# A change to a kernel

A Trainium2 kernel in raw Bass. Each change is traced through the code before it is run; then its result is given, and at the end why.

## The inputs

From the reference program:

~~~python
D_MODEL = 1024
BATCH = 1
SEQ = 1024
DEPTH = 1
ATT_HEADS = 8
ATT_KV_HEADS = 2
ATT_HEAD_DIM = 64
ATT_WIDTH = ATT_HEADS * ATT_HEAD_DIM
WINDOW = 128
ATT_BLOCK = 128
N_BUCKETS = 32
MAX_DISTANCE = 128
ML_HEADS = 4
ML_DQK = 64
ML_DV = 128
ML_WIDTH = ML_HEADS * ML_DV
ML_CHUNK = 64
CONV_K = 4
D_MIX = ATT_WIDTH + ML_WIDTH
IN_SPLITS = [ATT_WIDTH, ATT_KV_HEADS * ATT_HEAD_DIM, ATT_KV_HEADS * ATT_HEAD_DIM,
             ML_HEADS * ML_DQK, ML_HEADS * ML_DQK, ML_WIDTH, ML_WIDTH, ML_HEADS, ML_HEADS]
N_IN = sum(IN_SPLITS)
SPLIT_POINTS = [int(v) for v in np.cumsum(IN_SPLITS)[:-1]]
N_GROUPS = 4
EXPERTS_PER_GROUP = 4
N_EXPERTS = N_GROUPS * EXPERTS_PER_GROUP
TOP_K = 2
D_FF_EXPERT = 512
EPS = 1e-6
kernel_name = "hymba_swa_mlstm_hier_moe"
_drawn_inputs = setup_inputs
def setup_inputs(seed: int = 0) -> dict:
    key = jax.random.key(seed)
    ks = jax.random.split(key, 20)
    f32 = jnp.float32
    nrm = lambda k, shape, s: jax.random.normal(k, shape, f32) * s
    gate_b = jnp.concatenate([
        nrm(ks[9], (DEPTH, ML_HEADS), 0.1),
        jnp.linspace(3.0, 6.0, ML_HEADS, dtype=f32)[None, :] + nrm(ks[10], (DEPTH, ML_HEADS), 0.1)], axis=-1)
    return {
        "x": nrm(ks[0], (BATCH, SEQ, D_MODEL), 1.0),
        "rel_bias": nrm(ks[1], (N_BUCKETS, ATT_HEADS), 0.5),
        "norm_mix_g": 1.0 + nrm(ks[2], (DEPTH, D_MODEL), 0.02),
        "w_in": nrm(ks[3], (DEPTH, D_MODEL, N_IN), D_MODEL ** -0.5),
        "q_norm_g": 1.0 + nrm(ks[4], (DEPTH, ATT_HEAD_DIM), 0.02),
        "k_norm_g": 1.0 + nrm(ks[5], (DEPTH, ATT_HEAD_DIM), 0.02),
        "attn_sink": nrm(ks[6], (DEPTH, ATT_HEADS), 0.5),
        "conv_w": nrm(ks[7], (DEPTH, CONV_K, 2 * ML_HEADS * ML_DQK), CONV_K ** -0.5),
        "conv_b": nrm(ks[8], (DEPTH, 2 * ML_HEADS * ML_DQK), 0.02),
        "gate_b": gate_b,
        "mlstm_norm_g": 1.0 + nrm(ks[11], (DEPTH, ML_WIDTH), 0.02),
        "w_out": nrm(ks[12], (DEPTH, D_MIX, D_MODEL), D_MIX ** -0.5),
        "norm_ffn_g": 1.0 + nrm(ks[13], (DEPTH, D_MODEL), 0.02),
        "w_router_group": nrm(ks[14], (DEPTH, D_MODEL, N_GROUPS), D_MODEL ** -0.5),
        "b_router_group": nrm(ks[15], (DEPTH, N_GROUPS), 0.01),
        "w_router_expert": nrm(ks[16], (DEPTH, D_MODEL, N_EXPERTS), D_MODEL ** -0.5),
        "b_router_expert": nrm(ks[17], (DEPTH, N_EXPERTS), 0.01),
        "w_gate": nrm(ks[18], (DEPTH, N_EXPERTS, D_MODEL, D_FF_EXPERT), D_MODEL ** -0.5),
        "w_up": nrm(jax.random.fold_in(ks[18], 1), (DEPTH, N_EXPERTS, D_MODEL, D_FF_EXPERT), D_MODEL ** -0.5),
        "w_down": nrm(ks[19], (DEPTH, N_EXPERTS, D_FF_EXPERT, D_MODEL), D_FF_EXPERT ** -0.5),
    }
def setup_inputs(seed=0):
    import zlib
    import numpy as np
    out = dict(_drawn_inputs(seed))
    spreads = {}
    factors = {'q_norm_g': 6.43,
     'k_norm_g': 6.996,
     'attn_sink': 64.0,
     'conv_b': 2.866,
     'mlstm_norm_g': 10.103,
     'b_router_group': 62.3,
     'b_router_expert': 14.593,
     'norm_ffn_g': 3.235}
    for name, (base, spread) in spreads.items():
        noise = np.random.default_rng([zlib.crc32(name.encode()), seed]).standard_normal(out[name].shape)
        drawn = base * np.exp(spread * noise) if base else spread * noise
        out[name] = __import__('jax').numpy.asarray(drawn.astype(out[name].dtype))
    for name, factor in factors.items():
        out[name] = (out[name] * factor).astype(out[name].dtype)
    return out
~~~

## The kernel

This version passes the check below. Parts that the changes do not touch are left out, as marked.

~~~python
import concourse.bass as bass
from concourse import mybir
from contextlib import ExitStack
def hymba_layer_program(nc, x, rel_bias, norm_mix_g, w_in, q_norm_g, k_norm_g, attn_sink, conv_w, conv_b,
                        gate_b, mlstm_norm_g, w_out, norm_ffn_g, w_router_group, b_router_group,
                        w_router_expert, b_router_expert, w_gate, w_up, w_down, bucket_onehot, out):
    F32 = mybir.dt.float32
    I32 = mybir.dt.int32
    U32 = mybir.dt.uint32
    F32R = mybir.dt.float32r
    ALU = mybir.AluOpType
    ACT = mybir.ActivationFunctionType
    AX = mybir.AxisListType.X
    P = 128
    S, D = x.shape[1], x.shape[2]
    TILES = S // P
    KC = D // P
# ... lines 18 to 20 left out
    AW = HEADS * HD
    KVW = KVH * HD
    MH = gate_b.shape[1] // 2
# ... lines 24 to 31 left out
    NG = w_router_group.shape[2]
    NE = w_router_expert.shape[2]
    EPG = NE // NG
    FF = w_gate.shape[3]
    FC = FF // P
    HALF = D // 2
    EPS = 1e-6
# ... lines 39 to 45 stand in the diff
    ctx = ExitStack()
    with ctx:
        def sb(name, shape, dt=F32):
            return ctx.enter_context(nc.sbuf_tensor(name, shape, dt))
        def pb(name):
            return ctx.enter_context(nc.psum_tensor(name, [P, 512], F32))
        def sems(names):
            return [ctx.enter_context(nc.semaphore(n)) for n in names.split()]
# ... lines 54 to 60 left out
        NRES = KVG + CH
        PIECES, PW = 3 * FC, 2 * FF
        OUTP = D // P
# ... lines 64 to 67 left out
        hnT = sb("hnT", [P, KC, P])
        h2T = hnT
        wres = sb("w_res", [P, KC * NRES])
        wi = wres[:, :].rearrange("p (k n) -> p k n", k=KC)
        overlaid = ExitStack()
        def sb1(name, shape):
            return overlaid.enter_context(nc.sbuf_tensor(name, shape, F32))
# ... lines 75 to 89 left out
        ident = sb("ident", [P, P])
# ... lines 91 to 109 left out
        warm = sb("warm", [1, 2])
# ... lines 111 to 140 left out
        darg = sb("darg", [P, MH, P])
# ... lines 142 to 157 left out
        desti = sb("desti", [P, TILES, 2], I32)
        xg = hn
        yb = lg[:, :, :].rearrange("p a b -> p (a b)")
        NI = MAXT + 2
# ... lines 162 to 167 stand in the diff
        slot = [*pieces_of(wres, 6), slot_b[:, 0:PW], junk, gffn[:, :], xin[:, 0, :], xin[:, 1, :], h2[:, :]]
        slot_in = [*pieces_of(bias[:, :, :].rearrange("p h k -> p (h k)"), 2), h2[:, :], junk] * 2 + [h2[:, :], junk] * 2
        slot_out = [*pieces_of(wres, 6), gmix[:, :], wres[:, 0:PW]]
        EARLY = TILES - 3
        ints = sb("ints", [P, TCOLS + TILES], I32)
        route_e = sb("route_e", [P, TILES * (NG + 1)])
        iota_f, iota_m = sb("iota_f", [P, TCOLS]), sb("iota_m", [P, NG])
        off_e = sb("off_e", [P, TILES + 1, NE])
        Mall = sqk[:, 0:TILES * NE]
        onesm = kvg[:, 0:P]
        strict = darg[:, 0, :]
        mh = q_sb
        slot_1h = [hn[:, i * P:(i + 1) * P] for i in range(6)]
# ... lines 181 to 187 stand in the diff
                                 "ld_bias st_brow st_h st_ffn st_table st_zero")
        LDX = [ld_x0, ld_x1]
        (pool_const, pe_brow, dve_brow, pe_bias, dve_bias) = sems("pool_const pe_brow dve_brow pe_bias dve_bias")
        (pe_qkT, pe_hnT, pe_s0, pe_s1, pe_kvg, pe_g, pe_pT0, pe_pT1, pe_q, pe_pv0, pe_o, pe_cin, pe_st,
         pe_vm, pe_h, pe_u, pe_om, pe_mixT, pe_y0, pe_y1, pe_h2T, pe_r) = sems(
            "pe_qkT pe_hnT pe_s0 pe_s1 pe_kvg pe_g pe_pT0 pe_pT1 pe_q pe_pv0 pe_o pe_cin pe_st "
            "pe_vm pe_h pe_u pe_om pe_mixT pe_y0 pe_y1 pe_h2T pe_r")
        (act_v, act_qT, act_ssx, act_ln, act_hnT, act_p0, act_g, act_kvg, act_pT0, act_D, act_p1, act_q,
         act_pT1, act_cin, act_vm, act_mixT, act_qk, act_om, act_ssh, act_h2T, act_ssn) = sems(
            "act_v act_qT act_ssx act_ln act_hnT act_p0 act_g act_kvg act_pT0 act_D act_p1 act_q "
            "act_pT1 act_cin act_vm act_mixT act_qk act_om act_ssh act_h2T act_ssn")
        (dve_kg, dve_az, dve_hn, dve_nm0, dve_L0, dve_L1, dve_nm1, dve_ca, dve_hnT, dve_gT, dve_darg, dve_qg,
         dve_pT0, dve_pT1, dve_kw, dve_att, dve_sd, dve_qkn, dve_C, dve_mix, dve_mixT, dve_h,
         dve_h0, dve_hn2, dve_h2T, dve_rl, dve_cy, dve_sqk, dve_hss) = sems(
            "dve_kg dve_az dve_hn dve_nm0 dve_L0 dve_L1 dve_nm1 dve_ca dve_hnT dve_gT dve_darg dve_qg "
            "dve_pT0 dve_pT1 dve_kw dve_att dve_sd dve_qkn dve_C dve_mix dve_mixT dve_h "
            "dve_h0 dve_hn2 dve_h2T dve_rl dve_cy dve_sqk dve_hss")
        (pool_wr, pe_rp, act_rp) = sems("pool_router_pad pe_router_parts act_router_parts")
        (pool_rx, pool_rqk, pool_rhm, pool_rh, dve_const, dve_den) = sems("pool_rx pool_rqk pool_rhm pool_rh dve_const dve_den")
# ... lines 207 to 213 stand in the diff
         dve_mh, dve_mx, dve_hT, dve_y, pool_rowg, dve_wt) = sems(
            "ld_rows ld_gathered st_y act_hi lo_ready_w pe_mx pe_gateup pe_hT pe_down act_silu act_mx act_hT act_y "
            "dve_mh dve_mx dve_hT dve_y pool_rowg dve_wt")
        block = ctx.enter_context(nc.Block())
# ... lines 218 to 222 left out
        def wait(eng, sem, value):
            if not (isinstance(value, int) and value <= 0):
                eng.wait_ge(sem, value)
        class Chain:
            def __init__(self, eng, sem):
                self.eng, self.sem, self.base, self.n, self.start = eng, sem, 0, 0, 0
# ... lines 229 to 231 left out
            def at(self, base):
                self.base, self.n = self.start + base, 0
            def __call__(self, ins):
                self.n += 1
                ins.then_inc(self.sem, 1)
                self.wait(self.sem, self.base + self.n)
        def tiles(eng, body, chain=None, per_tile=0):
            base = 0
            def one(t, u, main, nxt, ahead, at):
# ... lines 241 to 256 left out
        def tiles2(eng, body, chain=None, per_tile=0):
            if chain is not None:
                chain.begin_tiles()
            def one(t, u, first, last):
# ... lines 261 to 276 left out
        def _(sp):
# ... lines 278 to 360 left out
            def load_piece(e, i):
                ei = slice(e, e + 1) if isinstance(e, int) else bass.ds(e, 1)
                dst = slot[i]
                if i < 2 * FC:
                    j, w = i // 2, (wg, wu)[i % 2]
                    dst, src = dst.rearrange("p (k n) -> p k n", k=2), w[ei, :, 2 * j:2 * j + 2, :].rearrange(
# ... lines 367 to 369 left out
                sp.dma_start(dst, src).then_inc(ld_piece[i], 16)
# ... lines 371 to 398 left out
            sp.wait_ge(pe_h2T, TILES)
            sp.wait_ge(st_h2, 16 * TILES)
            load_piece(0, 11)
# ... lines 402 to 410 stand in the diff
            chain = Chain(pool, pool_chain)
            chain(pool.memset(ident[:, :], 0.0))
            chain(pool.affine_select(out=ident[:, :], in_=ident[:, :], compare_op=ALU.not_equal, fill=1.0,
# ... lines 414 to 438 left out
            pool.memset(rows[:, :, 1], 0.0).then_inc(pool_const, 1)
# ... lines 440 to 449 left out
            def pwait(sem, value):
                pool.wait_ge(sem, value)
# ... lines 452 to 458 left out
            def scatter_early():
                pool.wait_ge(st_tab, 16)
                pool.wait_ge(dve_pay, 1)
                for t in range(EARLY):
                    for c in range(2):
                        pool.indirect_dma_start(
                            out=table, out_offset=bass.IndirectOffsetOnAxis(
                                ap=desti[:, t, c:c + 1].bitcast(U32), axis=0),
                            in_=pay[:, t, c, :], in_offset=None).then_inc(st_rows, 16)
# ... lines 468 to 478 left out
            def body2(t, u, first, last):
# ... lines 480 to 482 left out
                    scatter_early()
            tiles2(pool, body2, chain, 1)
            def gather():
# ... lines 486 to 498 stand in the diff
            gather()
            pool.wait_ge(dve_rows, 2)
            pool.wait_ge(pe_mx, 1)
# ... lines 502 to 508 stand in the diff
                pwait(pe_mx, t + 2)
                gather()
                pwait(act_y, t + 1)
# ... lines 512 to 518 stand in the diff
                last = pool.value_load(tabi[0:1, LAST + e:LAST + e + 1] if isinstance(e, int) else
# ... lines 520 to 531 stand in the diff
        def _(act):
            chain = Chain(act, act_chain)
            def cp(dst, src):
                return act.activation(dst, src, ACT.Copy)
            def hn_high(t):
                act.wait_ge(act_hnT, t + 2)
                act.wait_ge(dve_hnT, t + 2)
                cp(mxh[:, :, :], hnT[:, :, :]).then_inc(act_hnh, 1)
            def in_high(i):
                act.wait_ge(ld_piece[i], 16)
                cp(whi[:, i * PW:(i + 1) * PW], slot_in[i]).then_inc(hi0, 1)
            def out_high(i):
                act.wait_ge(ld_piece[i], 32)
                act.wait_ge(pe_om, TILES)
                act.activation(whi[:, i * PW:(i + 1) * PW], slot_out[i], ACT.Copy,
                               scale=gml[:, i - AW // P:i - AW // P + 1] if i >= AW // P else 1.0).then_inc(hi0, 1)
            def mix_high(t, u):
                act.wait_ge(pe_mixT, t + 1)
                for b in range(2):
                    cp(MX[u][0][:, 4 * b:4 * b + 4, :].rearrange("p a b -> p (a b)"), TB[b][:, :]).then_inc(act_mixT, 1)
# ... lines 552 to 562 left out
            def body(t, u, main, nxt, ahead):
                v = 1 - u
                if nxt:
                    act.wait_ge(pe_hnT, t + 2)
                    wait(act, pe_om, t + 1)
                    cp(hnT[:, 0:4, :].rearrange("p a b -> p (a b)"), T0[:, :]).then_inc(act_hnT, 1)
# ... lines 569 to 655 left out
                if nxt:
                    act.wait_ge(pe_om, t + 2)
                    wait(act, dve_mix, t + 1)
                    act.activation(osg, J0[:, :], ACT.Sigmoid).then_inc(act_om, 1)
            tiles(act, body, chain, 1)
            def h2T_half(t):
                act.wait_ge(pe_h2T, t + 1)
                cp(h2T[:, 0:4, :].rearrange("p a b -> p (a b)"), S0[:, :]).then_inc(act_h2T, 1)
            def router_parts(t):
                act.wait_ge(pe_rp, t + 1)
                cp(rpart[:, :], X0[:, 0:P]).then_inc(act_rp, 1)
            def body2(t, u, first, last):
# ... lines 668 to 673 left out
                if not first and not last:
# ... lines 675 to 677 left out
                if last:
                    router_parts(t - 1)
            tiles2(act, body2)
# ... lines 681 to 710 stand in the diff
            for i in range(4):
                split_hi(0, i, None)
            h2T_half(TILES - 1)
            split_hi(0, 4, None)
            router_parts(TILES - 1)
            for i in range(5, 2 * FC):
                split_hi(0, i, None)
            route_exp(TILES - EARLY, 2)
            for i in range(2 * FC, PIECES):
# ... lines 720 to 725 stand in the diff
                split(0, 2)
                hidden_hi(t, 0)
                split(2, 3)
                silu(t, 1)
                split(3, 5)
# ... lines 731 to 738 stand in the diff
                last = act.value_load(tabi[0:1, LAST + e:LAST + e + 1] if isinstance(e, int) else
# ... lines 740 to 746 stand in the diff
                def split(a, b):
                    for i in range(a, b):
                        split_hi(e + 1, i, last)
                tile(last, split)
            tile(inner_tiles(NE - 1), lambda a, b: None)
        @block.tensor
        def _(pe):
            def transposes(src, dst):
# ... lines 755 to 758 left out
                ins.then_inc(dst, 1)
# ... lines 760 to 763 left out
            def project(bank, group, done, main):
                w_h, w_l = (w[:, group * FC * PW:(group + 1) * FC * PW].rearrange("p (k n) -> p k n", k=KC)
                            for w in (whi, wlo))
                for k in range(KC):
                    if not main and k % 2 == 0:
                        pe.wait_ge(lo0, group * FC + k // 2 + 1)
# ... lines 770 to 772 left out
            pe.matmul(X0[0:HEADS, 0:P], rbt[:, 0:HEADS], rbt[:, HEADS:], start=True, stop=True).then_inc(pe_brow, 1)
# ... lines 774 to 778 left out
            def project_out(t, u, half):
# ... lines 780 to 786 left out
                cols = slice(half * HALF, (half + 1) * HALF)
# ... lines 788 to 965 left out
            def late_slots():
                pe.wait_ge(dve_h, TILES)
                n = len(slot_1h)
                for i in range(n):
                    pe.wait_ge(dve_onehot, i + 1)
                    ins = pe.matmul(J1[:, 0:2 * TCOLS], slot_1h[i], col_1h[i], start=(i == 0), stop=(i == n - 1))
                ins.then_inc(pe_late, 1)
# ... lines 973 to 992 left out
            tiles2(pe, body2)
            h2_T(TILES - 1)
            router(TILES - 1)
# ... lines 996 to 1002 stand in the diff
            dn_hi, lo_b = (w[:, 2 * FC * PW:].rearrange("p (c n) -> p c n", c=FC)
                            for w in (whi, wlo))
# ... lines 1005 to 1010 stand in the diff
                if half == 0:
                    wait(pe, dve_hT, 2 * t)
                for c in range(2):
                    ins = pe.transpose((S0, X0)[half][:, c * P:(c + 1) * P],
                                       mh[:, half * HF + c * P:half * HF + (c + 1) * P], ident[:, :])
                ins.then_inc(pe_hT, 1)
            def tile(t, e):
                pe.wait_ge(dve_mx, 2 * t + 2)
                wait(pe, dve_mh, 2 * t)
                for half, bank in enumerate((J0, J1)):
                    cols = slice(half * HF, (half + 1) * HF)
                    for k in range(KC):
                        if half == 0 and k % 2 == 0:
                            for i in (k, k + 1):
                                pe.wait_ge(*lo_ready(e, i))
                        ins = three(bank[:, :], mxh[:, k, :], mxl[:, k, :], gu_hi[:, :, k, cols], lo_a[:, :, k, cols],
                                    k == 0, k == KC - 1)
                        if half == 1 and k % 2 == 1:
                            ins.then_inc(pe_gup, 1)
                        if half == 1 and k == KC - 3:
                            hidden_T(t, 0)
                    if half == 0:
                        ins.then_inc(pe_gup, 1)
                rows_T(t + 1)
                wait(pe, act_y, t)
                wait(pe, dve_y, t)
                for c in range(FC):
                    if c == 1:
                        hidden_T(t, 1)
                    if c % 2 == 0:
                        pe.wait_ge(dve_hT, 2 * t + c // 2 + 1)
                    pe.wait_ge(*lo_ready(e, 2 * FC + c))
                    for half, b in enumerate((S1, O0)):
                        cols = slice(half * HALF, (half + 1) * HALF)
# ... lines 1045 to 1056 stand in the diff
        def _(dve):
            chain = Chain(dve, dve_chain)
            dve.wait_ge(pool_const, 6)
            dve.wait_ge(pe_brow, 1)
            dve.tensor_copy(brow[:, P:2 * P], X0[0:HEADS, 0:P]).then_inc(dve_brow, 1)
            dve.wait_ge(ld_gn, 16)
            chain(dve.tensor_scalar(gmix[:, :], gmix[:, :], float(D) ** 0.5, None, ALU.mult))
# ... lines 1064 to 1071 left out
            new = Space([vm[:, :, :].rearrange("p a b -> p (a b)"), qk[:, :, :].rearrange("p a b -> p (a b)"),
                         hnT[:, :, :].rearrange("p a b -> p (a b)")])
            def tt(out_, a, b, op):
                chain(dve.tensor_tensor(out_, a, b, op))
            def route_constants():
                ids, late_ids = new(TILES), new(TILES - EARLY)
                chain(dve.tensor_copy(iota_f[:, :], ints[:, 0:TCOLS]))
                chain(dve.tensor_scalar(iota_m[:, :], iota_f[:, 0:NG], -1.0e4, None, ALU.add))
                chain(dve.tensor_scalar(strict, tri[:, :], -0.5, None, ALU.is_gt))
                dve.tensor_tensor(strict, strict, ident[:, :], ALU.subtract)
                dve.memset(onesm, 1.0)
                dve.memset(off_e[:, :], 0.0)
                chain(dve.tensor_copy(ids, ints[:, TCOLS:]))
# ... lines 1085 to 1091 stand in the diff
                def bc(self, v, w):
                    return v.unsqueeze(2).to_broadcast([P, self.T, w])
                def first_max(self, vals, w):
                    T_ = self.T
                    mx, idx = new(T_), new(T_)
                    chain(dve.tensor_reduce(mx, vals, AX, ALU.max))
                    oh = new(T_ * w).rearrange("p (t n) -> p t n", n=w)
# ... lines 1099 to 1104 left out
                def groups(self):
                    a, b, T_ = self.a, self.b, self.T
# ... lines 1107 to 1118 left out
                def masks(self):
                    T_ = self.T
                    oh2, m2 = self.first_max(self.e2, EPG)
                    dve.tensor_tensor(route_e[:, T_ * NG:T_ * (NG + 1)], m2, self.m1, ALU.subtract).then_inc(dve_exps, 1)
# ... lines 1123 to 1129 left out
                def weights(self):
                    a, b, T_ = self.a, self.b, self.T
# ... lines 1132 to 1139 left out
                def slots(self):
                    a, b, T_ = self.a, self.b, self.T
# ... lines 1142 to 1162 left out
                def onehots(self, late_ids):
                    T_ = self.T
# ... lines 1165 to 1168 left out
                    for t in range(T_):
                        for c in range(2):
                            i = 2 * t + c
                            col = self.col[:, t, c:c + 1]
# ... lines 1173 to 1187 left out
            def in_low(i):
                dve.wait_ge(hi0, i + 1)
                at = slice(i * PW, (i + 1) * PW)
                dve.tensor_tensor(wlo[:, at], slot_in[i], whi[:, at].bitcast(F32), ALU.subtract).then_inc(lo0, 1)
            def out_low(i):
                dve.wait_ge(hi0, PIECES + i + 1)
                at = slice(i * PW, (i + 1) * PW)
# ... lines 1195 to 1370 left out
            def h2T_half(t):
                dve.wait_ge(pe_h2T, t + 1)
                dve.tensor_copy(h2T[:, 4:8, :].rearrange("p a b -> p (a b)"), S1[:, :]).then_inc(dve_h2T, 1)
# ... lines 1374 to 1378 left out
            early, late = Route(0, EARLY, 1), Route(EARLY, TILES, 2)
            def body2(t, u, first, last):
# ... lines 1381 to 1384 left out
                dve.tensor_tensor(xin[:, u, 0:HALF], J0[:, :], xin[:, u, 0:HALF], ALU.add).then_inc(dve_h0, 1)
                if not first:
                    h2T_half(t - 1)
# ... lines 1388 to 1394 stand in the diff
                    early.weights()
                    early.slots()
                    early.payload()
                dve.wait_ge(pe_y1, t + 1)
                dve.tensor_tensor(xin[:, u, HALF:], J1[:, :], xin[:, u, HALF:], ALU.add).then_inc(dve_h, 1)
# ... lines 1400 to 1410 left out
            def split_lo(e, i):
                dve.wait_ge(act_hi, e * PIECES + (i + 1))
                at = slice(order(i) * PW, order(i) * PW + PW)
                dve.tensor_tensor(wlo[:, at], slot[i], whi[:, at].bitcast(F32),
                                  ALU.subtract).then_inc(lo_ready(e, i)[0], 1)
# ... lines 1416 to 1421 left out
            for i in range(1, 3):
                split_lo(0, i)
            router_logits(TILES - 1)
            late.groups()
            late.masks()
# ... lines 1427 to 1467 stand in the diff
            def hidden(t, half):
                cols = slice(half * HF, (half + 1) * HF)
                dve.wait_ge(act_silu, 2 * t + half + 1)
                wait(dve, pe_hT, 2 * t)
                dve.tensor_tensor(mh[:, cols], sg[:, cols], (J0, J1)[half][:, HF:], ALU.mult).then_inc(dve_mh, 1)
            def rows_lo(t):
                for b in range(2):
                    dve.wait_ge(act_mx, 2 * t + b + 1)
                    at = slice(4 * b, 4 * b + 4)
                    dve.tensor_tensor(mxl[:, at, :].rearrange("p a b -> p (a b)"), TB[b][:, :],
                                      mxh[:, at, :].bitcast(F32).rearrange("p a b -> p (a b)"), ALU.subtract).then_inc(dve_mx, 1)
            def hidden_lo(t, half):
                dve.wait_ge(act_hT, 2 * t + half + 1)
                at = slice(2 * half, 2 * half + 2)
# ... lines 1482 to 1497 stand in the diff
                split(1, 2)
                hidden(t, 1)
                split(2, 3)
                hidden_lo(t, 1)
                rows_lo(t + 1)
                split(3, 2 * FC)
                weigh(t)
                split(2 * FC, PIECES)
            def inner_tiles(e):
                first = dve.value_load(tabi[0:1, FIRST + e:FIRST + e + 1] if isinstance(e, int) else
                                       tabi[0:1, bass.ds(e + FIRST, 1)], min_val=0, max_val=MAXT - 1)
                last = dve.value_load(tabi[0:1, LAST + e:LAST + e + 1] if isinstance(e, int) else
# ... lines 1510 to 1520 stand in the diff
            dve.wait_ge(dve_tab, 1)
            dve.wait_ge(dve_cols, 1)
            with dve.Fori(0, NE - 1) as e:
                last = inner_tiles(e)
                def split(a, b):
                    for i in range(a, b):
                        split_lo(e + 1, i)
# ... lines 1528 to 1561 left out
~~~

## The check

Each version is built for the chip and then run in the instruction-level simulator with its race detector on. The run must end, and the outputs must be finite and agree with the reference within bounds. A version can fail by a data race, a semaphore race, a deadlock, NaN or inf, wrong values, a read of memory that it has not written, or a refusal by the build. The simulator fills memory that was never written with NaN and refuses most reads of bytes that still belong to an earlier tile.

## Change 1, to the kernel above

~~~diff
--- before.py
+++ after.py
@@ -39,7 +39,9 @@
     NEG = -1.0e30
     NBK = rel_bias.shape[0]
     RLEN = 3 * P
-    MAXT = 2 * S // P + NE
+    HP = P // 2
+    HT = S // HP
+    MAXT = NE + (2 * S - 2 * P) // HP
     TCOLS = NE * S // P + 2
     OUTR = S + P
     x2 = x.rearrange("b s d -> (b s) d")
@@ -162,6 +164,13 @@
         FIRST, LAST, ROWS = 0, NE, 2 * NE
         tabi = sb("tabi", [1, 2 * NE + NI], I32)
         rows = sb("rows", [P, TCOLS, 2])
+        lists = hnT[:, :, :].rearrange("p a b -> p (a b)")[:, KC * P - 4 * TCOLS:].rearrange("p (a c) -> p a c", c=2)
+        whole, lower, upper = (lists[:, 0:NE * HT, :].rearrange("p (n c) w -> p n c w", c=2),
+                               *(lists[q * HP:(q + 1) * HP, 0:NE * HT, :].rearrange("p (e c h) w -> p e c h w", e=NE, h=2)
+                                 for q in range(2)))
+        order_t = sb("tile_order", [P, 1])
+        raw_rows = sb("rows_raw", [P, KC, HP])
+        raw_hidden = darg[:, 1:3, :]
         row_g, row_s = sb("row_g", [P, 1], I32), sb("row_s", [P, 1], I32)
         wt_t = sb("wt_t", [P, 2], F32)
         pieces_of = lambda b, n: [b[:, i * PW:(i + 1) * PW] for i in range(n)]
@@ -181,7 +190,9 @@
         col_1h = [*(lg[:, :, :].rearrange("p a b -> p (a b)")[:, i * 2 * TCOLS:(i + 1) * 2 * TCOLS] for i in range(3)),
                   *(cin[:, :, :].rearrange("p a b -> p (a b)")[:, i * 2 * TCOLS:(i + 1) * 2 * TCOLS] for i in range(2)),
                   q_sb[:, 0:2 * TCOLS]]
-        T0, T1, J0, J1, S0, S1, O0, X0 = [pb(f"bank_{n}") for n in "t0 t1 j0 j1 s0 s1 o0 x0".split()]
+        bank_t = ctx.enter_context(nc.psum_tensor("bank_t", [P, 2 * 512], F32))
+        T0, T1 = (bank_t[:, b * 512:(b + 1) * 512] for b in range(2))
+        J0, J1, S0, S1, O0, X0 = [pb(f"bank_{n}") for n in "j0 j1 s0 s1 o0 x0".split()]
         TB = [T0, T1]
         (ld_xn, ld_x0, ld_x1, ld_gn, ld_gf, ld_mix, st_mix, ld_w0, ld_w2, ld_wr, ld_c, ld_rb, ld_bias, st_brow, st_h, st_h2,
          st_tab, st_zero) = sems("ld_xnorm ld_x0 ld_x1 ld_gain ld_gain_ffn ld_mix st_mix ld_wkvg ld_wconv ld_wrouter ld_consts ld_relbias "
@@ -207,7 +218,8 @@
         (dve_chain, act_chain, pool_chain) = sems("dve_chain act_chain pool_chain")
         (dve_M, pe_pos, dve_pay, st_rows, dve_tab, dve_exps, act_exps) = sems(
             "dve_masks pe_positions dve_payload st_rows dve_tables dve_exponents act_exponentials")
-        (dve_onehot, pe_late, dve_rows, dve_cols) = sems("dve_onehots pe_late_slots dve_rows dve_columns")
+        (dve_onehot, pe_late, dve_rows, dve_cols, dve_lists, act_raw) = sems(
+            "dve_onehots pe_late_slots dve_rows dve_columns dve_lists act_raw_rows")
         (hi0, lo0, act_hnh, dve_hnl) = sems("hi_proj lo_proj act_hn_high dve_hn_low")
         ld_piece = sems(" ".join(f"ld_piece{j}" for j in range(PIECES)))
         (ld_rows, ld_g, st_y, act_hi, lo_ready_w, pe_mx, pe_gup, pe_hT, pe_dnp, act_silu, act_mx, act_hT, act_y,
@@ -402,9 +414,14 @@
             sp.wait_ge(st_rows, 16 * 2 * EARLY)
             sp.dma_start(rows[:, :, :], table_v).then_inc(ld_rows, 16)
             sp.wait_ge(pe_mx, 1)
+            sp.wait_ge(dve_tab, 1)
             with sp.Fori(1, NE) as e:
+                full = sp.value_load(tabi[0:1, bass.ds(e + (LAST - 1), 1)], min_val=0, max_val=MAXT - 1)
+                used_gu = [sp.snap(full * (FC + 1) + (j + 1)) for j in range(FC)]
+                used_dn = [sp.snap(full * FC + (c + 1)) for c in range(FC)]
                 for i in range(PIECES):
                     sp.wait_ge(*lo_ready(e - 1, i))
+                    sp.wait_ge(*((pe_gup, used_gu[i // 2]) if i < 2 * FC else (pe_dnp, used_dn[i - 2 * FC])))
                     load_piece(e, i)
         @block.gpsimd
         def _(pool):
@@ -486,13 +503,13 @@
                 pool.indirect_dma_start(
                     out=xg[:, :], out_offset=None, in_=ffn_in,
                     in_offset=bass.IndirectOffsetOnAxis(ap=row_g[:, 0:1].bitcast(U32), axis=0)).then_inc(ld_g, 16)
-            def scatter_add():
+            def scatter_add(n):
                 pool.indirect_dma_start(
-                    out=out, out_offset=bass.IndirectOffsetOnAxis(ap=row_s[:, 0:1].bitcast(U32), axis=0),
-                    in_=yb[:, :], in_offset=None, compute_op=ALU.add).then_inc(st_y, 16)
+                    out=out, out_offset=bass.IndirectOffsetOnAxis(ap=row_s[0:n, 0:1].bitcast(U32), axis=0),
+                    in_=yb[0:n, :], in_offset=None, compute_op=ALU.add).then_inc(st_y, 16)
             def pick(dst, t):
-                col = pool.value_load(tabi[0:1, bass.ds(t + ROWS, 1)], min_val=0, max_val=TCOLS - 1)
-                pool.tensor_copy(dst[:, :], rows[:, bass.ds(col, 1), 0:1].rearrange(
+                col = pool.value_load(tabi[0:1, bass.ds(t + ROWS, 1)], min_val=0, max_val=2 * TCOLS - 1)
+                pool.tensor_copy(dst[:, :], lists[:, bass.ds(col, 1), 0:1].rearrange(
                     "p a c -> p (a c)")).then_inc(pool_rowg, 1)
             pool.wait_ge(st_h2, 16 * TILES)
             pool.wait_ge(dve_rows, 1)
@@ -502,7 +519,8 @@
             gather()
             pool.wait_ge(st_h, 16 * TILES)
             pool.wait_ge(dve_tab, 1)
-            def tile(t):
+            pool.wait_ge(dve_lists, 4)
+            def tile(t, n):
                 pwait(ld_g, 16 * t + 32)
                 pick(row_g, t + 2)
                 pwait(pool_rowg, 2 * t + 1)
@@ -512,7 +530,7 @@
                 pwait(dve_y, t + 1)
                 pick(row_s, t)
                 pwait(pool_rowg, 2 * t + 2)
-                scatter_add()
+                scatter_add(n)
             def inner_tiles(e):
                 first = pool.value_load(tabi[0:1, FIRST + e:FIRST + e + 1] if isinstance(e, int) else
                                         tabi[0:1, bass.ds(e + FIRST, 1)], min_val=0, max_val=MAXT - 1)
@@ -520,12 +538,12 @@
                                        tabi[0:1, bass.ds(e + LAST, 1)], min_val=0, max_val=MAXT - 1)
                 with pool.If(first < last):
                     with pool.Fori(first, last) as t:
-                        tile(t)
+                        tile(t, HP)
                 return last
             with pool.Fori(0, NE - 1) as e:
-                tile(inner_tiles(e))
+                tile(inner_tiles(e), P)
             end = inner_tiles(NE - 1)
-            tile(end)
+            tile(end, P)
             pwait(st_y, 16 * end + 16)
             pwait(ld_g, 16 * end + 48)
         @block.scalar
@@ -681,30 +699,37 @@
             sg = cy[:, :, :].rearrange("p a b -> p (a b)")
             HF = FF // 2
             def silu(t, half):
-                act.wait_ge(pe_gup, (FC + 1) * t + (1 if half == 0 else FC + 1))
+                act.wait_ge(pe_gup, (FC + 1) * (t + 1) + (1 if half == 0 else FC + 1))
                 wait(act, dve_mh, 2 * t)
                 act.activation(sg[:, half * HF:(half + 1) * HF], (J0, J1)[half][:, 0:HF], ACT.Silu).then_inc(act_silu, 1)
             def rows_hi(t):
                 act.wait_ge(pe_mx, t + 1)
                 if not (isinstance(t, int) and t == 0):
-                    act.wait_ge(pe_gup, (FC + 1) * t)
+                    act.wait_ge(pe_gup, (FC + 1) * (t + 1))
                 for b in range(2):
                     cp(mxh[:, 4 * b:4 * b + 4, :].rearrange("p a b -> p (a b)"), TB[b][:, :]).then_inc(act_mx, 1)
+            def rows_raw(t):
+                cp(raw_rows[:, :, :], bank_t[:, :].rearrange("p (k n) -> p k n", k=KC)[:, :, 0:HP]).then_inc(act_raw, 1)
             def hidden_hi(t, half):
                 act.wait_ge(pe_hT, 2 * t + half + 1)
-                wait(act, pe_dnp, FC * t)
+                wait(act, pe_dnp, FC * (t + 1))
                 cp(mhh[:, 2 * half:2 * half + 2, :].rearrange("p a b -> p (a b)"),
                    (S0, X0)[half][:, 0:HF]).then_inc(act_hT, 1)
             def weigh(t):
-                act.wait_ge(pe_dnp, FC * (t + 1))
+                act.wait_ge(pe_dnp, FC * (t + 2))
                 act.wait_ge(dve_wt, t + 1)
                 act.wait_ge(st_y, 16 * t)
                 act.activation(yb[:, 0:HALF], S1[:, :], ACT.Copy, scale=wt_t[:, 0:1]).then_inc(act_y, 1)
+            def weigh_half(t):
+                act.wait_ge(pe_dnp, FC * (t + 2))
+                act.wait_ge(dve_wt, t + 1)
+                act.wait_ge(st_y, 16 * t)
+                act.activation(yb[0:HP, HALF:], S1[HP:, :], ACT.Copy, scale=wt_t[HP:, 0:1]).then_inc(act_y, 1)
             def split_hi(e, i, last):
                 act.wait_ge(ld_piece[i], e * 16 + (48 if i < OUTP else 32))
                 if last is not None:
                     sem, n = split_free(i)
-                    act.wait_ge(sem, last * (FC + 1) + n + 1 if i < 2 * FC else last * FC + n)
+                    act.wait_ge(sem, last * (FC + 1) + n + FC + 2 if i < 2 * FC else last * FC + n + FC)
                 at = order(i) * PW
                 cp(whi[:, at:at + PW], slot[i]).then_inc(act_hi, 1)
             act.wait_ge(pe_y1, TILES)
@@ -720,6 +745,7 @@
                 split_hi(0, i, None)
             act.wait_ge(dve_tab, 1)
             rows_hi(0)
+            rows_raw(0)
             def tile(t, split):
                 act.activation(warm[:, 0:1], warm[:, 1:2], ACT.Silu)
                 silu(t, 0)
@@ -731,8 +757,21 @@
                 hidden_hi(t, 1)
                 rows_hi(t + 1)
                 split(5, 2 * FC)
+                rows_raw(t + 1)
                 weigh(t)
                 split(2 * FC, PIECES)
+            def half_tile(t):
+                act.activation(warm[:, 0:1], warm[:, 1:2], ACT.Silu)
+                act.wait_ge(pe_gup, (FC + 1) * (t + 2))
+                wait(act, dve_mh, 2 * t)
+                act.activation(sg[:, 0:HF], J0[:, 0:HF], ACT.Silu).then_inc(act_silu, 2)
+                act.wait_ge(pe_hT, 2 * t + 2)
+                wait(act, pe_dnp, FC * (t + 1))
+                cp(raw_hidden.rearrange("p a b -> p (a b)"), S0[:, 0:HF])\
+                    .then_inc(act_hT, 2)
+                rows_hi(t + 1)
+                rows_raw(t + 1)
+                weigh_half(t)
             def inner_tiles(e):
                 first = act.value_load(tabi[0:1, FIRST + e:FIRST + e + 1] if isinstance(e, int) else
                                        tabi[0:1, bass.ds(e + FIRST, 1)], min_val=0, max_val=MAXT - 1)
@@ -740,7 +779,7 @@
                                       tabi[0:1, bass.ds(e + LAST, 1)], min_val=0, max_val=MAXT - 1)
                 with act.If(first < last):
                     with act.Fori(first, last) as t:
-                        tile(t, lambda a, b: None)
+                        half_tile(t)
                 return last
             with act.Fori(0, NE - 1) as e:
                 last = inner_tiles(e)
@@ -996,7 +1035,6 @@
             router_sum(TILES - 1)
             positions(TILES - EARLY, 2)
             late_slots()
-            pe.wait_ge(dve_tab, 1)
             HF = FF // 2
             gu_hi, lo_a = (w[:, 0:2 * FC * PW].rearrange("p (g k n) -> p g k n", g=2, k=KC)
                             for w in (whi, wlo))
@@ -1005,6 +1043,7 @@
             def rows_T(t):
                 pe.wait_ge(ld_g, 16 * (t + 1))
                 wait(pe, dve_mx, 2 * t)
+                wait(pe, act_raw, t)
                 transposes(xg, pe_mx)
             def hidden_T(t, half):
                 pe.wait_ge(dve_mh, 2 * t + half + 1)
@@ -1045,12 +1084,58 @@
                         ins = three(b[:, :], mhh[:, c, :], mhl[:, c, :], dn_hi[:, c, cols], lo_b[:, c, cols],
                                     c == 0, c == FC - 1)
                     ins.then_inc(pe_dnp, 1)
+            raw_gu = [[slot[2 * j + i].rearrange("p (k n) -> p k n", k=2) for i in range(2)] for j in range(FC)]
+            raw_both = [wres[:, 2 * j * PW:2 * (j + 1) * PW].rearrange("p (g k n) -> p g k n", g=2, k=2) for j in range(3)]
+            def half_tile(t, e):
+                pe.wait_ge(act_raw, t + 1)
+                wait(pe, dve_mh, 2 * t)
+                for k in range(KC):
+                    j, kk = k // 2, k % 2
+                    if kk == 0:
+                        for i in (k, k + 1):
+                            pe.wait_ge(ld_piece[i], e * 16 + (48 if i < OUTP else 32))
+                    for side in range(2):
+                        cols, out_ = slice(side * HF, (side + 1) * HF), J0[side * HP:(side + 1) * HP, :]
+                        if j < 3:
+                            ins = pe.matmul(out_, raw_rows[:, k, :], raw_both[j][:, :, kk, cols], start=(k == 0), stop=False,
+                                            skip_group_check=True)
+                    if j == 3:
+                        for g in range(2):
+                            for side in range(2):
+                                ins = pe.matmul(J0[side * HP:(side + 1) * HP, g * HF:(g + 1) * HF], raw_rows[:, k, :],
+                                                raw_gu[j][g][:, kk, side * HF:(side + 1) * HF], start=False,
+                                                stop=(k == KC - 1), skip_group_check=True)
+                    if kk == 1:
+                        ins.then_inc(pe_gup, 1 if j < 3 else 2)
+                rows_T(t + 1)
+                wait(pe, act_y, t)
+                wait(pe, dve_y, t)
+                pe.wait_ge(dve_mh, 2 * t + 2)
+                for c in range(2):
+                    ins = pe.transpose(S0[:, c * P:(c + 1) * P], mh[:, c * P:(c + 1) * P], ident[:, :])
+                ins.then_inc(pe_hT, 2)
+                pe.wait_ge(act_hT, 2 * t + 2)
+                for c in range(FC):
+                    pe.wait_ge(ld_piece[2 * FC + c], e * 16 + 32)
+                    for side in range(2):
+                        ins = pe.matmul(S1[side * HP:(side + 1) * HP, :], raw_hidden[:, c % 2, c // 2 * HP:(c // 2 + 1) * HP],
+                                        slot[2 * FC + c][:, side * HALF:(side + 1) * HALF], start=(c == 0), stop=(c == FC - 1))
+                    ins.then_inc(pe_dnp, 1)
             def expert(e):
                 first = pe.value_load(tabi[0:1, bass.ds(e + FIRST, 1)], min_val=0, max_val=MAXT - 1)
                 last = pe.value_load(tabi[0:1, bass.ds(e + LAST, 1)], min_val=0, max_val=MAXT - 1)
-                with pe.Fori(first, last + 1) as t:
-                    tile(t, e)
+                with pe.If(first < last):
+                    with pe.Fori(first, last) as t:
+                        half_tile(t, e)
+                tile(last, e)
+            def tile_order():
+                pe.wait_ge(dve_lists, 1)
+                pe.transpose(X0[0:1, 0:P], order_t[:, :], ident[:, :]).then_inc(pe_late, 1)
+            tile_order()
+            pe.sem_inc(pe_gup, FC + 1)
+            pe.sem_inc(pe_dnp, FC)
             rows_T(0)
+            pe.wait_ge(dve_tab, 1)
             with pe.Fori(0, NE) as e:
                 expert(e)
         @block.vector
@@ -1085,7 +1170,7 @@
                 for c in range(2):
                     dve.tensor_copy(pay[:, :, c, 0], ids)
                 chain(dve.tensor_scalar(late_ids, ids[:, EARLY:], -float(S), None, ALU.add))
-                return late_ids
+                return late_ids, ids
             class Route:
                 def __init__(self, a, b, n):
                     self.a, self.b, self.n, self.T = a, b, n, b - a
@@ -1388,7 +1473,7 @@
                 if not last:
                     mix_low(t + 1, 1 - u)
                 if prep:
-                    late.ids = route_constants()
+                    late.ids, late.tiles = route_constants()
                 if mid:
                     early.groups()
                 if last:
@@ -1427,41 +1512,60 @@
             late.weights()
             late.slots()
             late.onehots(late.ids)
+            cnt = off_e[:, TILES, :]
+            NH = HT - 2
+            thr, more = new(NH), new(NE * NH).rearrange("p (e k) -> p e k", e=NE)
+            te, cum = new(NE), new(NE)
+            chain(dve.tensor_scalar(thr, iota_f[:, 0:NH], float(HP), float(P), ALU.mult, ALU.add))
+            tt(more, cnt.unsqueeze(2).to_broadcast([P, NE, NH]), thr.unsqueeze(1).to_broadcast([P, NE, NH]), ALU.is_gt)
+            chain(dve.tensor_reduce(te, more, AX, ALU.add))
+            chain(dve.tensor_scalar(te, te, 1.0, None, ALU.add))
             dve.wait_ge(ld_rows, 16)
             dve.wait_ge(pe_late, 1)
+            dve.wait_ge(pe_h2T, TILES)
             chain(dve.tensor_tensor(rows[:, :, :], rows[:, :, :], J1[:, 0:2 * TCOLS].rearrange("p (c a) -> p a c", c=2),
                                     ALU.add))
-            dve.tensor_copy(row_g[:, :], rows[:, 0, 0:1]).then_inc(dve_rows, 1)
+            extra = new(1)
+            tt(extra, rows[:, 1, 0:1], rows[:, 0, 0:1], ALU.subtract)
+            dve.scalar_tensor_tensor(row_g[:, :], extra, more[:, 0, 0:1], rows[:, 0, 0:1], ALU.mult, ALU.add)\
+                .then_inc(dve_rows, 1)
+            ones_e = new(NE)
+            chain(dve.memset(ones_e, 1.0))
+            chain(dve.tensor_tensor_scan(cum, ones_e, te, 0.0, ALU.mult, ALU.add))
             one = slice(0, 1)
-            T_ = TILES
-            cnt = off_e[one, T_, :]
-            cmp = new(NE * (T_ - 1))[one, :].rearrange("p (e k) -> p e k", e=NE)
-            thr = new(T_ - 1)[one, :]
-            chain(dve.tensor_scalar(thr, iota_f[one, 1:T_], float(P), None, ALU.mult))
-            tt(cmp, cnt.unsqueeze(2).to_broadcast([1, NE, T_ - 1]), thr.unsqueeze(1).to_broadcast([1, NE, T_ - 1]),
-               ALU.is_gt)
-            te, cum = new(NE)[one, :], new(NE)[one, :]
-            chain(dve.tensor_reduce(te, cmp, AX, ALU.add))
-            chain(dve.tensor_scalar(te, te, 1.0, None, ALU.add))
-            on = new(NE)[one, :]
-            chain(dve.memset(on, 1.0))
-            chain(dve.tensor_tensor_scan(cum, on, te, 0.0, ALU.mult, ALU.add))
-            chain(dve.tensor_tensor(tabi[:, FIRST:FIRST + NE], cum, te, ALU.subtract))
-            dve.tensor_scalar(tabi[:, LAST:LAST + NE], cum, -1.0, None, ALU.add).then_inc(dve_tab, 1)
+            chain(dve.tensor_tensor(tabi[:, FIRST:FIRST + NE], cum[one, :], te[one, :], ALU.subtract))
+            dve.tensor_scalar(tabi[:, LAST:LAST + NE], cum[one, :], -1.0, None, ALU.add).then_inc(dve_tab, 1)
+            def order_of_tiles():
+                t_ = late.tiles[:, 0:1]
+                past, past_rows, ends = new(NE), new(NE), new(NE)
+                n_past, n_rows, n_end, at = new(1), new(1), new(1), new(1)
+                chain(dve.tensor_scalar(past, cum, t_, None, ALU.is_le))
+                chain(dve.tensor_reduce(n_past, past, AX, ALU.add))
+                tt(past_rows, past, te, ALU.mult)
+                chain(dve.tensor_reduce(n_rows, past_rows, AX, ALU.add))
+                chain(dve.tensor_scalar(ends, cum, t_, 1.0, ALU.subtract, ALU.is_equal))
+                chain(dve.tensor_reduce(n_end, ends, AX, ALU.add))
+                tt(at, t_, n_rows, ALU.subtract)
+                chain(dve.tensor_scalar(at, at, 2.0, None, ALU.add))
+                chain(dve.scalar_tensor_tensor(n_end, n_end, at, at, ALU.mult, ALU.subtract))
+                chain(dve.scalar_tensor_tensor(at, n_past, float(HT), n_end, ALU.mult, ALU.subtract))
+                dve.tensor_scalar(order_t[:, :], at, float(2 * TCOLS - 1), None, ALU.min).then_inc(dve_lists, 1)
+            order_of_tiles()
+            def list_columns():
+                chain(dve.tensor_copy(lists[:, 0::2, :], rows[:, :, :]))
+                top = rows[0:HP, 0:NE * (HT // 2), :].rearrange("p (e c) w -> p e c w", e=NE)
+                low = rows[HP:, 0:NE * (HT // 2), :].rearrange("p (e c) w -> p e c w", e=NE)
+                dve.tensor_copy(upper[:, :, 1:, 0, :], top[:, :, 1:, :]).then_inc(dve_lists, 1)
+                dve.tensor_copy(upper[:, :, :, 1, :], low).then_inc(dve_lists, 1)
+                dve.tensor_copy(lower[:, :, :, 1, :], low).then_inc(dve_lists, 1)
             def columns():
-                big = new(NI * NE)[one, :].rearrange("p (t e) -> p t e", e=NE)
-                skip, col = new(NE)[one, :], new(NI)[one, :]
-                chain(dve.tensor_scalar(skip, te, -1.0, float(S // P), ALU.mult, ALU.add))
-                tt(big, cum.unsqueeze(1).to_broadcast([1, NI, NE]),
-                   iota_f[one, 0:NI].unsqueeze(2).to_broadcast([1, NI, NE]), ALU.is_le)
-                tt(big, big, skip.unsqueeze(1).to_broadcast([1, NI, NE]), ALU.mult)
-                chain(dve.tensor_reduce(col, big, AX, ALU.add))
-                tt(col, col, iota_f[one, 0:NI], ALU.add)
-                dve.tensor_scalar(tabi[:, ROWS:ROWS + NI], col, float(TCOLS - 1), None, ALU.min).then_inc(dve_cols, 1)
+                dve.wait_ge(pe_late, 2)
+                dve.tensor_copy(tabi[:, ROWS:ROWS + NI], X0[0:1, 0:NI]).then_inc(dve_cols, 1)
                 dve.wait_ge(dve_cols, 1)
+                dve.wait_ge(dve_lists, 4)
                 dve.wait_ge(ld_g, 16)
-                at = dve.value_load(tabi[0:1, ROWS + 1:ROWS + 2], min_val=0, max_val=TCOLS - 1)
-                dve.tensor_copy(row_g[:, :], rows[:, bass.ds(at, 1), 0:1].rearrange("p a c -> p (a c)"))\
+                at = dve.value_load(tabi[0:1, ROWS + 1:ROWS + 2], min_val=0, max_val=2 * TCOLS - 1)
+                dve.tensor_copy(row_g[:, :], lists[:, bass.ds(at, 1), 0:1].rearrange("p a c -> p (a c)"))\
                     .then_inc(dve_rows, 1)
             sg = cy[:, :, :].rearrange("p a b -> p (a b)")
             HF = FF // 2
@@ -1482,16 +1586,32 @@
                 dve.tensor_tensor(mhl[:, at, :].rearrange("p a b -> p (a b)"), (S0, X0)[half][:, 0:HF],
                                   mhh[:, at, :].bitcast(F32).rearrange("p a b -> p (a b)"), ALU.subtract).then_inc(dve_hT, 1)
             def weigh(t):
-                dve.wait_ge(pe_dnp, FC * (t + 1))
+                dve.wait_ge(pe_dnp, FC * (t + 2))
                 dve.wait_ge(dve_wt, t + 1)
                 dve.wait_ge(st_y, 16 * t)
                 dve.tensor_scalar(yb[:, HALF:], O0[:, :], wt_t[:, 0:1], None, ALU.mult).then_inc(dve_y, 1)
+            def pick_weights(t):
+                col = dve.value_load(tabi[0:1, bass.ds(t + ROWS, 1)], min_val=0, max_val=2 * TCOLS - 1)
+                dve.tensor_copy(wt_t[:, 0:1], lists[:, bass.ds(col, 1), 1:2].rearrange("p a c -> p (a c)"))\
+                    .then_inc(dve_wt, 1)
+            def half_tile(t):
+                wait(dve, act_y, t)
+                wait(dve, dve_y, t)
+                pick_weights(t)
+                dve.wait_ge(act_silu, 2 * t + 2)
+                wait(dve, pe_hT, 2 * t)
+                dve.tensor_tensor(mh[:, 0:HF], sg[:, 0:HF], J0[:, HF:], ALU.mult).then_inc(dve_mh, 2)
+                dve.wait_ge(act_hT, 2 * t + 2)
+                dve.sem_inc(dve_hT, 2)
+                rows_lo(t + 1)
+                dve.wait_ge(pe_dnp, FC * (t + 2))
+                dve.wait_ge(dve_wt, t + 1)
+                dve.wait_ge(st_y, 16 * t)
+                dve.tensor_scalar(yb[0:HP, 0:HALF], S1[0:HP, :], wt_t[0:HP, 0:1], None, ALU.mult).then_inc(dve_y, 1)
             def tile(t, split):
                 wait(dve, act_y, t)
                 wait(dve, dve_y, t)
-                col = dve.value_load(tabi[0:1, bass.ds(t + ROWS, 1)], min_val=0, max_val=TCOLS - 1)
-                dve.tensor_copy(wt_t[:, 0:1], rows[:, bass.ds(col, 1), 1:2].rearrange("p a c -> p (a c)")
-                                .bitcast(F32)).then_inc(dve_wt, 1)
+                pick_weights(t)
                 hidden(t, 0)
                 split(0, 1)
                 hidden_lo(t, 0)
@@ -1510,11 +1630,14 @@
                                       tabi[0:1, bass.ds(e + LAST, 1)], min_val=0, max_val=MAXT - 1)
                 with dve.If(first < last):
                     with dve.Fori(first, last) as t:
-                        tile(t, lambda a, b: None)
+                        half_tile(t)
                 return last
-            for i in range(3, 2 * FC):
+            for i in range(3, 6):
                 split_lo(0, i)
             rows_lo(0)
+            for i in range(6, 2 * FC):
+                split_lo(0, i)
+            list_columns()
             columns()
             for i in range(2 * FC, PIECES):
                 split_lo(0, i)
~~~

### Trace

1. Hunks in order.
- Constants: HP=64, HT=16, MAXT=16+(2048-256)//64=44 (was 32), NI=46, TCOLS=130.
- New views and tensors: `lists` (tail of hnT), `whole`/`lower`/`upper`, `order_t`, `raw_rows` [128,8,64], `raw_hidden` = darg[:,1:3].
- T0/T1 become halves of one two-bank `bank_t`.
- New semaphores dve_lists, act_raw.
- SP: waits dve_tab; weight reloads also wait on pe_gup/pe_dnp computed from LAST[e-1].
- Pool: `scatter_add(n)`, `pick` reads `lists`, waits dve_lists>=4, inner tiles scatter 64 rows.
- ACT: pe_gup/pe_dnp thresholds shifted by one tile; `rows_raw`, `weigh_half`, `half_tile`.
- PE: dve_tab wait moved after `rows_T(0)`; act_raw wait; `half_tile`; `tile_order`; `sem_inc` of 5 and 4.
- DVE: counts on all partitions, first `row_g`, `order_of_tiles`, `list_columns`, new `columns`, `pick_weights`, `half_tile`, splits reordered.

2. Shapes and space. hnT has 1024 floats per partition; `lists` takes 504..1023, 520 floats, 260 columns; the limit 2*TCOLS-1=259 fits. PSUM: 2+6=8 banks as before. SBUF grows by 2 KiB (raw_rows) plus a few bytes; the total cannot be formed from the printed allocations. Half tiles per expert are ceil((cnt-128)/64); with one expert at most 1024 rows and 2048 in all, two experts give 14+14=28, total 44, last index 43=MAXT-1. NH=14 thresholds run 128..960 and cover 1024.

3. Scratch `new` ends in hnT. Could `Space` allocations reach float 504 of hnT? New demand is about 14+224+32+17+48+4=339 floats; the removed `big` was 34*16=544 plus `cmp` 112. Demand shrinks, but the body of `Space` is left out, so the overlap is not decided here.

4. pe_gup. The pre-increment gives 5; a full tile adds 1+4, a half tile 1+1+1+2=5, so tile t ends at 5(t+2). `silu(t,0)` waits 5(t+1)+1, half 1 and ACT `half_tile` wait 5(t+2): correct. `rows_hi(t+1)` waits 5(t+2), gate/up of t done. `split_hi`: last*5+n+6 is the old value plus 5. pe_dnp starts at 4, tile t ends at 4(t+2), matching `weigh`; `hidden_hi` waits 4(t+1), the end of t-1.

5. SP reloads. `used_gu[j]` = 5*full+j+1. For full=0 this is 1..4, met by the pre-increment; expert e-1 then has no half tile. For full=2, half tiles 0,1: tile 1 starts at 10, its j=0 increment gives 11 = 5*2+1, so slot[0], slot[1] are reloaded after the last raw read. For j=3 the count jumps 13 to 15 against 14; only that increment passes it. `used_dn[c]` = 4*2+c+1 = 9..12, tile 1's increments. The overwrite of the slots is ordered.

6. Deadlock at start? DVE `order_of_tiles` gives dve_lists=1; PE `tile_order` gives pe_late=2, then `rows_T(0)` waits ld_g>=16, fed by dve_rows=1, issued before. ACT `rows_hi(0)` needs dve_tab and pe_mx=1; DVE `rows_lo(0)` follows; `list_columns` brings dve_lists to 4; `columns` passes. Is X0 free for the transpose? dve_lists=1 comes after `router_logits`, and X0's next PE write `hidden_T(t,1)` waits dve_mh, issued after `columns` and `dve.wait_ge(dve_cols, 1)`. No cycle.

7. Per-tile counters in half tiles: act_silu +2, dve_mh +2, pe_hT +2, act_hT +2, dve_hT +2, dve_mx +2, act_raw +1. `rows_T(t+1)` waits act_raw>=t+1, `rows_raw(t)` done, before T0/T1 are overwritten. `dve.sem_inc(dve_hT, 2)` is a sequencer increment, but it follows `wait_ge(act_hT, 2t+2)`, which marks the only S0 read complete, so it guards what `hidden_T` needs.

8. `rows_raw(t+1)` overwrites raw_rows after `rows_hi(t+1)` waited pe_gup>=5(t+2): PE's reads are complete. It reads 1024 PSUM floats in one strided ACT operand inside one tensor.

9. PSUM readers of T0/T1. `rows_raw` has no wait. ACT order in `half_tile` and at start: cp T0 (act_mx +1), cp T1 (+1), `rows_raw` over T0 then T1. DVE `rows_lo` reads T0 after act_mx>=2t+1 and T1 after act_mx>=2t+2. So DVE reads T0 while ACT reads T1 and then T0 again, and DVE reads T1 while `rows_raw` reads it. Does any line separate them? PE waits on both dve_mx and act_raw, but that orders only the next write. At t=0, `rows_hi(0); rows_raw(0)` are adjacent and DVE's `rows_lo(0)` is released by act_mx=1 and 2. Both cover all 128 partitions of the same banks. The Trainium skill, "PSUM — Partial Sum Buffer", states that a ScalarE read and a VectorE read on one bank and quadrant collide, reads against reads included, and that colliding readers mostly get wrong data. The passing code avoided this: ACT left T0 before DVE entered it. In full `tile`, `split(5, 2*FC)` precedes `rows_raw`, and its waits are on ld_piece, pe_gup and split_free's semaphore, whose definition is left out; no dve_mx wait is printed. This is an unordered same-bank pair on every run, first at tile 0.

10. Other PSUM sharing. S1 in half tiles: ACT reads partitions 64..127, DVE 0..63, different quadrants, allowed by the same page. J0: DVE reads after act_silu. Accumulation in J0: `start=(k == 0)` per side clears only that side's two quadrants; the k=0 matmul writes all 512 columns; j=3 adds on column halves. Sound.

11. Index arithmetic. `at` ends as n_past*16 - (n_end-1)*(t-n_rows+2): last tile gives column 16e, the whole 128 rows; inner tile i gives 16e+2+i. Column 16e+2c holds rows of chunk c, upper half replaced by the top 64 for c>=1; odd columns hold the low 64 twice. First `row_g`: rows column 1 if cnt0>128, whose top 64 match list column 2, the only part raw_rows keeps. Past the end n_past=16 gives 256+, clamped to 259; odd columns 257, 259 are not written by `list_columns`. With cum total T, t=T gives 258 (written), t=T+1 gives 259, picked by `pick(row_g, t+2)` at the last tile. Those floats hold old h2T data, converted to an index for the final gather: a late out-of-bounds risk.

12. `list_columns`: the first copy is chained; the three later copies write disjoint column/partition sets, each with one SBUF input. `weigh_half` shifts partitions 64.. to 0.. with scale on 64..; printed rules do not refuse it, though it is a build risk.

13. Weighing. Step 9 is certain on every schedule and stands ahead of the expert loops in the code of ACT and DVE. Step 11's stale column 259 comes only at the last tile. Build refusals (SBUF growth, partition shift) are possible but not shown. The forecast is a PSUM bank conflict between `rows_raw(0)` and `rows_lo(0)`.

Verdict before the run: it fails with a data race (chance of passing: 14 in 100).

### Result

The version failed with a data race.

~~~text
PsumBankConflict: PSUM bank conflict (core 0): DVE READ(bank_t) and the earlier Activation READ(bank_t) both use PSUM bank 0, partitions 0-31, and nothing orders them: the earlier instruction is Activation instruction #405 and engine DVE is only synchronized with Activation instructions through #403.
Prior Instruction I-1559 : ACT Activation out=[dt.float32@rows_raw_set:[[512, 128], [1, 512]]] in=[dt.float32@bank_t_set:[[1024, 128], [128, 8], [1, 64]], 0, 1, 0] func=ActivationFunctionType.Copy  update:S[act_raw_rows]++1
Current Instruction I-4817 : DVE TensorTensor wait:S[act_mx]>=1 out=[dt.float32r@rows_low_set:[[1024, 128], [1, 512]]] in=[dt.float32@bank_t_set:[[1024, 128], [1, 512]], dt.float32@rows_high_set:[[1024, 128], [1, 512]]] op=AluOpType.subtract  update:S[dve_mx]++1
~~~

## Trying a fix

Step 9 found this fault. Activation #405, update `act_raw_rows`, is `rows_raw(0)` reading `bank_t`; DVE's `act_mx>=1` reaches only #403, the T0 copy. A repair must order `rows_raw` against both `rows_lo` reads. Step 11's stale column 259, the clamp's value, is mended too.

~~~diff
--- before.py
+++ after.py
@@ -710,4 +710,5 @@
                     cp(mxh[:, 4 * b:4 * b + 4, :].rearrange("p a b -> p (a b)"), TB[b][:, :]).then_inc(act_mx, 1)
             def rows_raw(t):
+                act.wait_ge(dve_mx, 2 * t + 2)
                 cp(raw_rows[:, :, :], bank_t[:, :].rearrange("p (k n) -> p k n", k=KC)[:, :, 0:HP]).then_inc(act_raw, 1)
             def hidden_hi(t, half):
@@ -1550,5 +1551,5 @@
                 chain(dve.scalar_tensor_tensor(n_end, n_end, at, at, ALU.mult, ALU.subtract))
                 chain(dve.scalar_tensor_tensor(at, n_past, float(HT), n_end, ALU.mult, ALU.subtract))
-                dve.tensor_scalar(order_t[:, :], at, float(2 * TCOLS - 1), None, ALU.min).then_inc(dve_lists, 1)
+                dve.tensor_scalar(order_t[:, :], at, float(2 * TCOLS - 2), None, ALU.min).then_inc(dve_lists, 1)
             order_of_tiles()
             def list_columns():
~~~

`dve_mx` reaches 2t+2 when both `rows_lo(t)` reads are complete, so `rows_raw(t)` follows them in the startup, full and half tiles. Those reads need only `act_mx` from the earlier `rows_hi(t)`, so no cycle appears in the printed code. Clamping at 258 keeps every expert column, since these end at 255, and selects a written one past the end. Left-out space reuse, another race in the half tiles, or accuracy may still fail the run. Chance of passing: 70 in 100.

The patched version passed the check.

The run confirms that `rows_raw` now follows both `rows_lo` reads; the patched version was not run on a chip. The wait cures the fault and gives up the overlap of those reads. The 258 clamp was not tested alone, so its need is not proven. "Those reads need only `act_mx`" is false: `rows_lo` also stands in VectorE's order behind waits such as `act_hi` at the start and `act_hT` in the tiles. In the printed code ScalarE issues the instructions that meet those waits before `rows_raw`, so they close no cycle.

## Why change 1 failed

The rule is in the Trainium skill, "PSUM — Partial Sum Buffer": two engines on one bank × quadrant at once collide, reads against reads included. Before the change each `act_mx` increment marked ScalarE's last read of its bank before VectorE entered it.

On a chip, reads that overlap in time would raise `PSUM_COLLISION` (status 1004) and mostly return wrong data (not run).

The trace in hindsight. Step 9 decided it, naming `rows_raw(0)` against `rows_lo(0)` and the read-against-read rule.

Step 8 is false in "reads 1024 PSUM floats": the operand spans both banks but reads 8×64 = 512 per partition.

The build doubts of steps 2, 12 and 13 are settled, since the version built and reached the simulator. Step 11's column 259 recounts correctly and was not reached in the failing run; the patched version clamps to 258.

Step 3 rested on the left-out `Space`, step 6 on `router_logits`, and step 9's full-tile remark on `split_free`.

To carry over. When a change adds an access to a PSUM bank that another engine also reads or writes, check that semaphore waits, direct or through another engine, order the two accesses wherever they share a quadrant, two reads included. That both readers wait for the same TensorE write does not order them, and a wait on an earlier instruction of the other engine does not cover a later read by that engine.
